# A change to a kernel

A Trainium2 kernel in raw Bass. Each change is traced through the code before it is run; then its result is given, and at the end why.

## The inputs

From the reference program:

~~~python
D_MODEL = 1024
BATCH = 1
SEQ = 512
DEPTH = 2
DEC_BATCH = 1
DEC_SEQ = 32
PAST_LEN = 128
CHUNK = 64
N_EVEN = (DEPTH + 1) // 2
N_ODD = DEPTH // 2
ALPHA = (2 * DEPTH) ** 0.25
BETA = (8 * DEPTH) ** -0.25
LN_EPS = 1e-5
D_MIX = D_MODEL
GLA_HEADS = 4
GLA_DV = D_MIX // 2 // GLA_HEADS
GLA_DK = GLA_DV // 2
GLA_GATE_RANK = 16
GLA_GATE_TAU = 16.0
POOL_GROUPS = 4
POOL_WIDTH = D_MIX // 2
POOL_CH = POOL_WIDTH // POOL_GROUPS
POOL_WINDOWS = (2, 4, 8, 16)
POOL_HIST = 15
D_IN_EVEN = 2 * GLA_HEADS * GLA_DK + 2 * GLA_HEADS * GLA_DV + GLA_GATE_RANK + POOL_WIDTH
MLA_HEADS = 8
MLA_NOPE = 64
MLA_ROPE = 32
MLA_V = 64
MLA_Q_RANK = 256
MLA_KV_RANK = 128
ROPE_THETA = 10000.0
ATTN_Q_BLOCK = 128
MLA_SCALE = (MLA_NOPE + MLA_ROPE) ** -0.5
GMLP_GROUPS = 4
GMLP_WIDTH = D_MIX - MLA_HEADS * MLA_V
GMLP_CH = GMLP_WIDTH // GMLP_GROUPS
GMLP_CHUNK = 128
D_IN_ODD = MLA_Q_RANK + MLA_KV_RANK + MLA_ROPE + 2 * GMLP_WIDTH
N_GROUPS = 4
EXPERTS_PER_GROUP = 8
TOP_K = 2
~~~

The reference program's inputs, by name, type and shape:

~~~text
x_prompt: float32 [1, 512, 1024]
x_sample: float32 [1, 32, 1024]
state_gla: float32 [1, 1, 4, 64, 128]
state_pool: float32 [1, 1, 15, 512]
cache_mla_ckv: float32 [1, 1, 128, 128]
cache_mla_kpe: float32 [1, 1, 128, 32]
w_in_even: float32 [1, 1024, 2064]
w_gate_up: float32 [1, 16, 256]
b_gate: float32 [1, 256]
gla_norm_g: float32 [1, 128]
pool_w: float32 [1, 4, 128, 128]
pool_scale: float32 [1, 512]
w_out_even: float32 [1, 1024, 1024]
w_in_odd: float32 [1, 1024, 1440]
mla_q_norm_g: float32 [1, 256]
mla_w_uq: float32 [1, 256, 768]
mla_kv_norm_g: float32 [1, 128]
mla_w_uk: float32 [1, 128, 512]
mla_w_uv: float32 [1, 128, 512]
gmlp_norm_g: float32 [1, 512]
gmlp_norm_b: float32 [1, 512]
gmlp_ws: float32 [1, 4, 128, 128]
gmlp_bs: float32 [1, 4, 128]
w_out_odd: float32 [1, 1024, 1024]
ln_mix_g: float32 [2, 1024]
ln_mix_b: float32 [2, 1024]
router_group_w: float32 [2, 1024, 4]
router_group_b: float32 [2, 4]
router_expert_w: float32 [2, 1024, 32]
router_expert_b: float32 [2, 32]
expert_w1: float32 [2, 32, 1024, 256]
expert_w3: float32 [2, 32, 1024, 256]
expert_w2: float32 [2, 32, 256, 1024]
ln_ffn_g: float32 [2, 1024]
ln_ffn_b: float32 [2, 1024]
~~~

## The kernel

This version passes the check below. Parts that the changes do not touch are left out, as marked.

~~~python
import concourse.bass as bass
from concourse import mybir
from contextlib import ExitStack
import numpy as np
F32 = mybir.dt.float32
I32 = mybir.dt.int32
U32 = mybir.dt.uint32
ALU = mybir.AluOpType
ACT = mybir.ActivationFunctionType
AX = mybir.AxisListType
P = 128
DM = 1024
KT = DM // P
SEQ, DEC, PAST = 512, 32, 128
TOK = SEQ + DEC
ROWS = [128, 128, 128, 128, 32]
NT = len(ROWS)
DEPTH = 2
ALPHA = float((2 * DEPTH) ** 0.25)
EPS = 1e-5
NE, DE = 32, 256
NG, EPG = 4, 8
SLOTS = 64
OVER = 2 * TOK // SLOTS + 1
MAXB = NE + OVER
EXTRA = [2, 5, 8, 11]
PEELED = 12
BIG = 1e30
HALF = DM // 2
MH, MN, MR, MV = 8, 64, 32, 64
QW, QR = MN + MR, 256
AW, MW = QR + P + MR, 512
SCALE = float((MN + MR) ** -0.5)
GH, GK, GV, GR = 4, 64, 128, 16
# ... lines 35 to 38 left out
def constant_table():
# ... lines 40 to 45 left out
    put(c, "iota", np.tile(np.arange(P)[None, :], (P, 1)))
    put(c, "iota_slot", np.tile((np.arange(P) % SLOTS)[None, :], (P, 1)))
# ... lines 48 to 51 left out
    put(c, "fills", np.tile(np.arange(9)[None, :] * SLOTS, (P, 1)))
    put(c, "pairs", np.tile(np.arange(OVER // 2)[None, :] * 2.0, (P, 1)))
# ... lines 54 to 61 left out
        before = (i[:, None] - P) > (i[None, :] - w)
# ... lines 63 to 84 left out
class Constants:
    def __init__(self, nc, ctx, S, group, name):
        first, width = S.places["group " + group]
        self.places, self.tile = S.places, ctx.enter_context(nc.sbuf_tensor(name, [P, width], F32))
# ... lines 89 to 92 left out
class Stage(ExitStack):
# ... lines 94 to 96 left out
    def sb(self, name, shape, dt=F32):
        return self.enter_context(self.nc.sbuf_tensor(self.prefix + name, shape, dt))
    def sem(self, name):
        self.sems.append(self.nc.alloc_semaphore(self.prefix + "s_" + name))
        return self.sems[-1]
# ... lines 102 to 109 left out
        self.sem, self.n = sem, 0
# ... lines 111 to 158 left out
class Weights(Stage):
    W13, W2 = KT * 2 * DE, 2 * DM
    def __init__(self, nc, S, layer):
        super().__init__(nc, f"w{layer}_")
        self.S, self.layer, self.more = S, layer, None
        self.in13 = [self.sem(f"in13_{j}") for j in range(2 + len(EXTRA))]
        self.in2 = [self.sem(f"in2_{j}") for j in range(2 + len(EXTRA))]
# ... lines 166 to 180 left out
    def load13(self, sp, e, j):
        for i, name in enumerate(("expert_w1", "expert_w3")):
            sp.dma_start(self.w13(j)[:, i, :, :, :], self.S.d[name][self.layer, bass.ds(e, 1), :, :].rearrange("e (h p k) n -> p (e h) k n", h=2, k=4)).then_inc(self.in13[j], 16)
    def load2(self, sp, e, j):
        sp.dma_start(self.w2(j), self.S.d["expert_w2"][self.layer, bass.ds(e, 1), :, :].rearrange("e (p f) n -> p (e f) n", f=2)).then_inc(self.in2[j], 16)
    def load_first(self, sp, places):
        for m in range(PEELED):
            if self.turn[m] == 1 and self.place[m] in places:
                self.load13(sp, m, self.place[m])
                self.load2(sp, m, self.place[m])
def out_products(T, lower, upper, t, catT, wo):
    n = ROWS[t]
    if t < 4:
        for h, bank in enumerate((lower, upper)):
            for k in range(KT):
                mm = T.matmul(bank[0:n, :], catT[:, k, 0:n], wo[:, k, h * HALF:(h + 1) * HALF], start=(k == 0), stop=(k == KT - 1))
    else:
        for k in range(KT):
            for q in range(4):
                mm = T.matmul(lower[DEC * q:DEC * (q + 1), 0:256], catT[:, k, 0:n], wo[:, k, q * 256:(q + 1) * 256], start=(k == 0), stop=(k == KT - 1))
    return mm
def residual(V, lower, upper, t, x_tok, s):
    n = ROWS[t]
    parts = [(lower[0:n, :], HALF), (upper[0:n, :], HALF)] if t < 4 else [(lower[DEC * q:DEC * (q + 1), 0:256], 256) for q in range(4)]
    for i, (y, width) in enumerate(parts):
        cols = slice(i * width, (i + 1) * width)
        ins = V.scalar_tensor_tensor(s[0:n, cols], x_tok[0:n, t, cols], ALPHA, y, ALU.mult, ALU.add)
    return ins
def even_mixer(nc, S, W):
    bank, x_tok, ident = S.bank, S.x_tok, S.ident("ident")
    QK = 2 * GH * GK
    VW = GH * GV
    COLS = [0, QK, QK + VW, QK + 2 * VW + GR]
    GCOL = QK + 2 * VW
    CH = [(0, 64), (64, 128)]
    with Stage(nc, "m0_") as ctx:
        sb, sem = ctx.sb, ctx.sem
        C = Constants(nc, ctx, S, "even", "m0_const")
        w = [S.shared[:, c * KT * 512:(c + 1) * KT * 512].rearrange("p (k n) -> p k n", k=KT) for c in range(4)]
        wg = sb("wg", [P, KT, GR])
        wo = sb("wo", [P, KT, DM])
        xT = sb("xT", [P, KT, TOK])
        gT = sb("gT", [32, TOK])
        wgu = sb("wgu", [GR + 1, GH * GK])
        pw = sb("pw", [P, 4, P])
        pscale = sb("pscale", [P, 4])
        gn = sb("gn", [P, GV])
        hist = sb("hist", [15, 512])
        state = sb("state", [P, 2, 2, GV])
        state_s = sb("state_s", [P, 2, 2, GV])
        qk = sb("qk", [P, 2, QK])
        v = sb("v", [P, 2, VW])
        r = sb("r", [P, 2, VW])
        xp = sb("xp", [P, 3, 512])
        za = sb("za", [P, 256])
        zb = sb("zb", [P, 256])
        la = zb
        bT = sb("bT", [P, 2, P])
        dm_ = sb("dmid", [P, 2, P])
        de = sb("dend", [P, 2, P])
        e1 = sb("e1", [P, 4, 2, P])
        q1 = sb("q1", [P, 2, 2, P])
        k1, k2 = e1[:, 1, :, :], e1[:, 2, :, :]
        q2 = sb("q2", [P, 2, P])
        k2t = sb("k2t", [P, 256])
        sT = sb("sT", [P, GH, P])
        ssq = sb("ssq", [P, GH])
        rs = sb("rs", [P, GH])
        sq = S.shared[:, 4 * KT * 512:4 * KT * 512 + GV]
        co = sb("co", [P, VW])
        er = co
        mixT = sb("mixT", [P, 4, P])
        catT = sb("catT", [P, KT, P])
        s = sb("s", [P, DM])
        ln = Norm(nc, sb, sem, "mix")
        x_in, c_in, g_in, small = sem("x_in"), sem("c_in"), sem("g_in"), sem("small")
        w_in = [sem(f"w_in{c}") for c in range(4)]
        wo_in, st_out = sem("wo_in"), sem("st_out")
        p_xT, a_xT, p_g, a_g = sem("p_xT"), sem("a_xT"), sem("p_g"), sem("a_g")
        p_in, in_sb = sem("p_in"), sem("in_sb")
        p_z, d_la, p_b, d_q, p_s, d_s = sem("p_z"), sem("d_la"), sem("p_b"), sem("d_q"), sem("p_s"), sem("d_s")
        p_k2, a_k2, p_mix, a_mix, p_pool, a_pool = sem("p_k2"), sem("a_k2"), sem("p_mix"), sem("a_mix"), sem("p_pool"), sem("a_pool")
        p_sps, p_oc, d_st, d_o, p_c, a_c = sem("p_sps"), sem("p_oc"), sem("d_st"), sem("d_o"), sem("p_c"), sem("a_c")
        p_y, d_y, a_gate, d_gate, a_exp, d_d, a_sq, d_sq, a_rs = (sem(x) for x in ("p_y", "d_y", "a_gate", "d_gate", "a_exp", "d_d", "a_sq", "d_sq", "a_rs"))
        a_er, d_r, g_r, d_zero = sem("a_er"), sem("d_r"), sem("g_r"), sem("d_zero")
        dch, ach = Chain(sem("d_chain")), Chain(sem("a_chain"))
        NCH = [2, 2, 2, 2, 1]
        CDONE = [0, 2, 4, 6, 8, 9]
        block = ctx.enter_context(nc.Block(no_gpsimd_drain=True))
        D = S.d
        @block.sync
        def _(sp):
            sp.dma_start(x_tok[:, 0:2, :], D["x_prompt"][0, 0:256, :].rearrange("(t p) d -> p t d", p=P)).then_inc(x_in, 16)
            sp.dma_start(S.ident.tile[:], S.ident.source).then_inc(c_in, 16)
            sp.dma_start(x_tok[:, 2:4, :], D["x_prompt"][0, 256:512, :].rearrange("(t p) d -> p t d", p=P)).then_inc(x_in, 16)
            sp.dma_start(x_tok[0:DEC, 4, :], D["x_sample"][0]).then_inc(x_in, 16)
            win = D["w_in_even"][0].rearrange("(k p) n -> p k n", p=P)
            sp.dma_start(wg[:], win[:, :, GCOL:GCOL + GR]).then_inc(g_in, 16)
            for c in range(4):
                sp.dma_start(w[c], win[:, :, COLS[c]:COLS[c] + 512]).then_inc(w_in[c], 16)
            sp.dma_start(wo[:], D["w_out_even"][0].rearrange("(k p) n -> p k n", p=P)).then_inc(wo_in, 16)
            sp.wait_ge(p_in, 4 * NT)
            W.load_first(sp, range(2))
            for t, dst in ((3, S.o["gla_state_prompt"]), (4, S.o["gla_state_sample"])):
                sp.wait_ge(d_st, CDONE[t + 1])
                src = state if t == 3 else state_s
                for h in range(2):
                    sp.dma_start(dst[0, 0].rearrange("(m h) k v -> h k m v", h=2)[h], src[64 * h:64 * h + 64, :, h, :]).then_inc(S.out_done, 16)
            for t in range(NT):
                sp.wait_ge(ln.done, t + 1)
                n = ROWS[t]
                sp.dma_start(S.x_rows.rearrange("(t h) c -> t (h c)", h=2)[t * P:t * P + n, :], x_tok[0:n, t, :]).then_inc(st_out, 16)
            sp.wait_ge(st_out, 16 * NT)
        @block.scalar
        def _(act):
            A = nc.scalar
            def alink(ins):
                act.wait_ge(ach.sem, ach.inc(ins))
            act.dma_start(C.tile[:], C.source).then_inc(small, 16)
            act.dma_start(wgu[0:GR, :], D["w_gate_up"][0]).then_inc(small, 16)
            act.dma_start(wgu[GR:GR + 1, :], D["b_gate"][0:1, :]).then_inc(small, 16)
            act.dma_start(pw[:], D["pool_w"][0].rearrange("g c d -> c g d")).then_inc(small, 16)
            act.dma_start(pscale[:], D["pool_scale"]).then_inc(small, 16)
            act.dma_start(gn[:], D["gla_norm_g"][0:1, :].to_broadcast([P, GV])).then_inc(small, 16)
            act.dma_start(hist[:], D["state_pool"][0, 0]).then_inc(small, 16)
            act.wait_ge(d_zero, 3)
            for h in range(2):
                act.dma_start(state_s[64 * h:64 * h + 64, :, h, :], D["state_gla"][0, 0].rearrange("(m h) k v -> h k m v", h=2)[h]).then_inc(small, 16)
            act.dma_start(ln.g[:], D["ln_mix_g"][0:1, :].to_broadcast([P, DM])).then_inc(small, 16)
            act.dma_start(ln.b[:], D["ln_mix_b"][0:1, :].to_broadcast([P, DM])).then_inc(small, 16)
            for i in range(2 * NT):
                t, h = i // 2, i % 2
                n = ROWS[t]
                act.wait_ge(p_xT, i + 1)
                A.activation(xT[:, 4 * h:4 * h + 4, t * P:t * P + n], bank[i % 4][:].rearrange("p (k n) -> p k n", k=4)[:, :, 0:n], ACT.Copy).then_inc(a_xT, 1)
            act.wait_ge(p_g, 1)
            for h in range(2):
                ins = A.activation(gT[0:GR, h * 272:(h + 1) * 272], bank[4 + h][0:GR, 0:272], ACT.Copy)
            ins.then_inc(a_g, 1)
            def evacuate(t, c):
                n = ROWS[t]
                act.wait_ge(p_in, 4 * t + c + 1)
                if t >= 2:
                    if c == 0:
                        act.wait_ge(p_b, t - 1)
                    elif c == 1:
                        act.wait_ge(p_oc, CDONE[t - 1])
                    elif c == 2:
                        act.wait_ge(d_o, t - 1)
# ... lines 330 to 387 left out
        def _(dve):
            V = nc.vector
# ... lines 390 to 397 left out
            for t, n in enumerate(ROWS):
# ... lines 399 to 455 left out
                dve.wait_ge(p_y, t + 1)
                link(residual(V, bank[2], bank[3], t, x_tok, s))
                dve.sem_inc(d_y, 1)
                ln.vector(dve, t, n, s, x_tok[:, t, :])
        @block.gpsimd
        def _(pool):
            G = nc.gpsimd
            pool.wait_ge(small, 176)
            for t, n in enumerate(ROWS):
                pool.wait_ge(d_r, t + 1)
                G.tensor_tensor(r[0:n, t % 2, :].rearrange("p (h v) -> p h v", h=GH), r[0:n, t % 2, :].rearrange("p (h v) -> p h v", h=GH),
                                gn[0:n, :].unsqueeze(1).to_broadcast([n, GH, GV]), ALU.mult).then_inc(g_r, 1)
                if t >= 3:
                    pool.wait_ge(in_sb, 4 * t + 4)
                    dst = S.o["pool_state_prompt"] if t == 3 else S.o["pool_state_sample"]
                    pool.dma_start(dst[0, 0], xp[n - 15:n, t % 3, :]).then_inc(S.out_pool, 16)
                ln.pool(pool, t, n, s, x_tok[:, t, :])
            pool.wait_ge(ln.done, NT)
            pool.wait_ge(S.out_pool, 32)
        @block.tensor
        def _(pe):
            T = nc.tensor
            pe.wait_ge(c_in, 16)
            for t, n in enumerate(ROWS):
                if t == 0:
                    pe.wait_ge(x_in, 48)
                for h in range(2):
# ... lines 483 to 485 left out
                    for q in range(4):
                        k = 4 * h + q
                        mm = T.transpose(bank[i % 4][:, q * P:q * P + n], x_tok[0:n, t, k * P:(k + 1) * P], ident[0:n, 0:n])
                    mm.then_inc(p_xT, 1)
            pe.wait_ge(a_xT, 2 * NT)
# ... lines 491 to 516 left out
            for t, n in enumerate(ROWS):
# ... lines 518 to 591 left out
                pe.wait_ge(a_c, t + 1)
                pe.wait_ge(wo_in, 16)
                if t >= 1:
                    pe.wait_ge(d_y, t)
                mm = out_products(T, bank[2], bank[3], t, catT, wo)
                mm.then_inc(p_y, 1)
def odd_mixer(nc, S, W):
    bank, x_tok, ident, D = S.bank, S.x_tok, S.ident("ident"), S.d
    KEYS = SEQ + PAST + DEC
    FIRST, FW = [0, AW, AW + MW], [AW, MW, MW]
    KPOS = [0, 128, 256, 384, SEQ + PAST]
    with Stage(nc, "m1_") as ctx:
        sb = ctx.sb
        qT = sb("qT", [P, MH, TOK])
        kT = sb("kT", [P, MH, KEYS])
        val = sb("val", [P, NT + 1, MH * MV])
        u = sb("u", [P, NT, MW])
        with Stage(nc, "m1w_") as wc, ExitStack() as inner:
# ... lines 610 to 617 left out
            combine(nc, S, 0, (xT, load_w))
            pc = inner.enter_context(Stage(nc, "m1p_"))
            pb, sem = pc.sb, pc.sem
            C = Constants(nc, pc, S, "rope", "m1_const")
# ... lines 622 to 655 left out
            dch, ach, gch = Chain(sem("d_chain")), Chain(sem("a_chain")), Chain(sem("g_chain"))
            block = pc.enter_context(nc.Block(no_gpsimd_drain=True))
            @block.sync
            def _(sp):
                for t, n in enumerate(ROWS):
                    sp.wait_ge(d_n, t + 1)
                    sp.wait_ge(d_kpe, t + 1)
                    part = (lambda a: a[0, 0, t * P:t * P + n, :]) if t < 4 else (lambda a: a[0, 0])
                    which = "prompt" if t < 4 else "sample"
                    sp.dma_start(part(S.o["mla_ckv_" + which]), ckvn[0:n, t, :]).then_inc(S.out_done, 16)
                    sp.dma_start(part(S.o["mla_kpe_" + which]), kst[0:n, t, MN:QW]).then_inc(S.out_done, 16)
                sp.wait_ge(g_vn, NT)
                sp.dma_start(S.o["gmlp_v_sample"][0, 0], gv[0:DEC, (NT - 1) % 2, :]).then_inc(S.out_done, 16)
                sp.wait_ge(S.out_done, S.OUT_ODD)
            @block.scalar
            def _(act):
                A = nc.scalar
# ... lines 673 to 750 left out
            def _(dve):
                V = nc.vector
# ... lines 753 to 817 left out
            def _(pool):
                G = nc.gpsimd
                G.memset(qT[QW:P, :, :], 0.0).then_inc(g_zero, 1)
                G.memset(kT[QW:P, :, :], 0.0).then_inc(g_zero, 1)
                pool.wait_ge(g_zero, 2)
                pool.wait_ge(small, 128)
                for t, n in enumerate(ROWS):
                    i = t % 2
                    pool.wait_ge(d_vs, t + 1)
                    pool.wait_ge(gch.sem, gch.inc(G.tensor_tensor(gv[0:n, i, :], gv[0:n, i, :], vg[0:n, :], ALU.mult)))
                    G.tensor_tensor(gv[0:n, i, :], gv[0:n, i, :], vb[0:n, :], ALU.add).then_inc(g_vn, 1)
                pool.wait_ge(g_vn, NT)
            @block.tensor
            def _(pe):
                T = nc.tensor
# ... lines 833 to 892 left out
                        pe.wait_ge(a_qT, t)
                    for h in range(MH):
                        mm = T.transpose(bank[6 + h // 4][0:QW, (h % 4) * P:(h % 4) * P + n], qr[0:n, h, :], ident[0:n, 0:n])
                    mm.then_inc(p_qT, 1)
                pe.wait_ge(cache_in, 32)
                pe.wait_ge(d_val, NT)
                small_transposes(NT, PAST, False)
                pe.wait_ge(d_val, NT + 1)
                pe.wait_ge(in_sb, 3 * NT)
                for i in range(8):
                    pair, part = i // 2, i % 2
                    keys = slice(0, SEQ) if part == 0 else slice(SEQ, KEYS)
                    if i >= 4:
                        pe.wait_ge(a_k, i - 3)
                    if i == 3:
                        pe.wait_ge(d_val, NT + 2)
                    if i == 2:
                        pe.wait_ge(d_gated, NT)
                    T.matmul(bank[i % 4][:, 0:keys.stop - keys.start], wuk[:, pair * P:(pair + 1) * P], ckvT[:, keys], start=True, stop=True).then_inc(p_k, 1)
                pe.wait_ge(a_qT, NT)
                for i, (at, rows) in enumerate([(0, P), (128, P), (256, P), (384, P), (SEQ, PAST), (SEQ + PAST, DEC)]):
                    if i >= 4:
                        pe.wait_ge(d_val, NT + 2 + i - 3)
                    T.matmul(bank[4 + i % 4][0:rows, :], ckvT[:, at:at + rows], wuv[:], start=True, stop=True).then_inc(p_val, 1)
        with Stage(nc, "m1a_") as ac:
            ab, sem = ac.sb, ac.sem
            wo = ab("wo", [P, KT, DM])
            pr = ab("pr", [P, 3, SEQ])
            pT = ab("pT", [P, 4, 4, P])
            mx = ab("mx", [P, 3])
            nb = ab("nb", [P, 3])
            den = ab("den", [P, 3])
            diag = ab("diag", [P, 3, P])
            free = S.shared[:, 2 * (W.W13 + W.W2):]
            catT, s = free[:, 0:KT * P].rearrange("p (k n) -> p k n", k=KT), free[:, KT * P:KT * P + DM]
            ln = Norm(nc, ab, sem, "mix")
            wo_in, ln_in, st_out = sem("wo_in"), sem("ln_in"), sem("st_out")
            p_s, d_nb, a_p, d_den, g_diag, p_pT, d_pT, p_o, a_o, p_c, a_c, p_y, d_y = (
                sem(x) for x in ("p_s", "d_nb", "a_p", "d_den", "g_diag", "p_pT", "d_pT", "p_o", "a_o", "p_c", "a_c", "p_y", "d_y"))
            dch = Chain(sem("d_chain"))
            items = [(t, h) for t in range(NT) for h in range(MH)]
            KB = [[(k, k * P, P) for k in range(t + 1)] for t in range(4)] + [[(4, SEQ, PAST), (5, SEQ + PAST, DEC)]]
            WIDTH = [sum(r for _, _, r in b) for b in KB]
            OUT_AT = 2
            LN_AT = OUT_AT + 2
            N_ITEMS = len(items)
            def tile_before(i, head):
                t, h = items[i]
                return t - 1 if t >= 1 and h == head else None
            block = ac.enter_context(nc.Block(no_gpsimd_drain=True))
            @block.sync
            def _(sp):
                sp.dma_start(wo[:], D["w_out_odd"][0].rearrange("(k p) n -> p k n", p=P)).then_inc(wo_in, 16)
                sp.dma_start(ln.g[:], D["ln_mix_g"][1:2, :].to_broadcast([P, DM])).then_inc(ln_in, 16)
                sp.dma_start(ln.b[:], D["ln_mix_b"][1:2, :].to_broadcast([P, DM])).then_inc(ln_in, 16)
                W.load_first(sp, range(2))
                for t, n in enumerate(ROWS):
                    sp.wait_ge(ln.done, t + 1)
                    sp.dma_start(S.x_rows.rearrange("(t h) c -> t (h c)", h=2)[t * P:t * P + n, :], x_tok[0:n, t, :]).then_inc(st_out, 16)
                sp.wait_ge(st_out, 16 * NT)
            @block.tensor
            def _(pe):
                T = nc.tensor
                def scores(i):
                    t, h = items[i]
                    n, first = ROWS[t], KB[t][0][1]
                    if i >= 3:
                        pe.wait_ge(a_p, i - 2)
                    T.matmul(bank[i % 3][0:n, 0:WIDTH[t]], qT[:, h, t * P:t * P + n], kT[:, h, first:first + WIDTH[t]], start=True, stop=True).then_inc(p_s, 1)
                def turn(i):
                    t, h = items[i]
                    n = ROWS[t]
                    pe.wait_ge(g_diag, i + 1)
                    if i >= 2:
                        pe.wait_ge(d_pT, i - 1)
                    for b, (_, at, rows) in enumerate(KB[t]):
                        mm = T.matmul(bank[3 + i % 2][0:rows, b * P:b * P + n], pr[0:n, i % 3, b * P:b * P + rows], diag[0:n, i % 3, 0:n],
                                      start=(b == 0), stop=(b == len(KB[t]) - 1), skip_group_check=True)
                    mm.then_inc(p_pT, 1)
                def weigh(pair):
                    t, h = items[2 * pair]
                    n = ROWS[t]
                    pe.wait_ge(d_pT, 2 * pair + 2)
                    if h == 0 and t >= 1:
                        pe.wait_ge(a_o, t)
                    for b, (slot, _, rows) in enumerate(KB[t]):
                        for e in range(2):
                            mm = T.matmul(bank[5][MV * e:MV * (e + 1), h // 2 * P:h // 2 * P + n], val[0:rows, slot, (h + e) * MV:(h + e + 1) * MV],
                                          pT[0:rows, (2 * pair + e) % 4, b, 0:n], start=(h == 0 and b == 0), stop=(h == MH - 2 and b == len(KB[t]) - 1),
                                          skip_group_check=True)
                    mm.then_inc(p_o, 1)
                def output(t):
                    n = ROWS[t]
                    if t >= 1:
                        pe.wait_ge(d_y, t)
                    else:
                        pe.wait_ge(wo_in, 16)
                    for k in range(4):
                        mm = T.transpose(bank[6][:, k * P:k * P + n], u[0:n, t, k * P:(k + 1) * P], ident[0:n, 0:n])
                    mm.then_inc(p_c, 1)
                    pe.wait_ge(a_o, t + 1)
                    pe.wait_ge(a_c, t + 1)
                    mm = out_products(T, bank[6], bank[7], t, catT, wo)
                    mm.then_inc(p_y, 1)
                scores(0)
                scores(1)
                for i in range(N_ITEMS):
                    if i + 2 < N_ITEMS:
                        scores(i + 2)
                    if i >= 2 and i % 2 == 0:
                        weigh(i // 2 - 1)
                    turn(i)
                    if tile_before(i, OUT_AT) is not None:
                        output(tile_before(i, OUT_AT))
                weigh(N_ITEMS // 2 - 1)
                output(NT - 1)
            @block.scalar
            def _(act):
                A = nc.scalar
                def heads(t):
                    act.wait_ge(p_o, MH // 2 * (t + 1))
                    if t >= 1:
                        act.wait_ge(p_y, t)
                    n = ROWS[t]
                    A.activation(catT[:, 0:4, 0:n], bank[5][:].rearrange("p (k n) -> p k n", k=4)[:, :, 0:n], ACT.Copy).then_inc(a_o, 1)
                def gated(t):
                    n = ROWS[t]
                    act.wait_ge(p_c, t + 1)
                    A.activation(catT[:, 4:8, 0:n], bank[6][:].rearrange("p (k n) -> p k n", k=4)[:, :, 0:n], ACT.Copy).then_inc(a_c, 1)
                for i, (t, h) in enumerate(items):
                    n = ROWS[t]
                    act.wait_ge(d_nb, i + 1)
                    if i >= 3:
                        act.wait_ge(p_pT, i - 2)
                        act.wait_ge(d_den, i - 2)
                    A.activation(pr[0:n, i % 3, 0:WIDTH[t]], bank[i % 3][0:n, 0:WIDTH[t]], ACT.Exp, bias=nb[0:n, i % 3:i % 3 + 1], scale=SCALE,
                                 accum_out=den[0:n, i % 3:i % 3 + 1]).then_inc(a_p, 1)
                    if tile_before(i, 1) is not None:
                        heads(t - 1)
                    if tile_before(i, OUT_AT) is not None:
                        gated(t - 1)
                    if tile_before(i, LN_AT + 1) is not None:
                        ln.scalar(act, t - 1, ROWS[t - 1])
                heads(NT - 1)
                gated(NT - 1)
                ln.scalar(act, NT - 1, DEC)
            @block.vector
            def _(dve):
                V = nc.vector
                def link(ins):
                    dve.wait_ge(dch.sem, dch.inc(ins))
                def maximum(i):
                    t, h = items[i]
                    n, j = ROWS[t], i % 3
                    dve.wait_ge(p_s, i + 1)
                    if t < 4:
                        link(V.memset(bank[j][0:64, WIDTH[t] - 64:WIDTH[t]], -BIG))
                    if i >= 3:
                        dve.wait_ge(a_p, i - 2)
                    link(V.reduce_max(mx[0:n, j:j + 1], bank[j][0:n, 0:WIDTH[t]], AX.X))
                    V.tensor_scalar(nb[0:n, j:j + 1], mx[0:n, j:j + 1], -SCALE, None, ALU.mult).then_inc(d_nb, 1)
                def denominator(i):
                    n, j = ROWS[items[i][0]], i % 3
                    dve.wait_ge(a_p, i + 1)
                    V.reciprocal(den[0:n, j:j + 1], den[0:n, j:j + 1]).then_inc(d_den, 1)
                def turned(i):
                    t, h = items[i]
                    n = ROWS[t]
                    dve.wait_ge(p_pT, i + 1)
                    if i >= 4:
                        dve.wait_ge(p_o, i // 2 - 1)
                    if t < 4:
                        V.tensor_copy(pT[:, i % 4, 0:t + 1, 0:n], bank[3 + i % 2][:].rearrange("p (b n) -> p b n", b=4)[:, 0:t + 1, 0:n]).then_inc(d_pT, 1)
                    else:
                        V.tensor_copy(pT[:, i % 4, 0, 0:n], bank[3 + i % 2][:, 0:n])
                        V.tensor_copy(pT[0:DEC, i % 4, 1, 0:n], bank[3 + i % 2][0:DEC, P:P + n]).then_inc(d_pT, 1)
                def output(t):
                    n = ROWS[t]
                    dve.wait_ge(p_y, t + 1)
                    if t >= 1:
                        dve.wait_ge(ln.done, t)
                    link(residual(V, bank[6], bank[7], t, x_tok, s))
                    dve.sem_inc(d_y, 1)
                dve.wait_ge(ln_in, 32)
                maximum(0)
                maximum(1)
                denominator(0)
                for i in range(N_ITEMS):
                    t, h = items[i]
                    if tile_before(i, OUT_AT + 1) is not None:
                        output(t - 1)
                    if i + 2 < N_ITEMS:
                        maximum(i + 2)
                    turned(i)
                    if i + 1 < N_ITEMS:
                        denominator(i + 1)
                    if tile_before(i, LN_AT) is not None:
                        ln.statistics(dve, t - 1, ROWS[t - 1], s)
                    if tile_before(i, LN_AT + 1) is not None:
                        ln.centre(dve, t - 1, ROWS[t - 1], s)
                    if tile_before(i, LN_AT + 3) is not None:
                        ln.finish(dve, t - 1, ROWS[t - 1], s, x_tok[:, t - 1, :])
                output(NT - 1)
                ln.vector(dve, NT - 1, DEC, s, x_tok[:, NT - 1, :])
            @block.gpsimd
            def _(pool):
                pool.wait_ge(ln_in, 32)
                for i, (t, h) in enumerate(items):
                    n, j = ROWS[t], i % 3
                    pool.wait_ge(d_den, i + 1)
                    if i >= 3:
                        pool.wait_ge(p_pT, i - 2)
                    nc.gpsimd.tensor_scalar(diag[0:n, j, 0:n], ident[0:n, 0:n], den[0:n, j:j + 1], None, ALU.mult).then_inc(g_diag, 1)
                pool.wait_ge(ln.done, NT)
def moe(nc, S, W):
    bank, x_tok, ident, gates = S.bank, S.x_tok, S.ident("ident"), S.gates
    layer, place, turn = W.layer, W.place, W.turn
    L = f"l{layer}_"
    with Stage(nc, L) as ctx:
        sb = ctx.sb
        W.more = sb("more", [P, len(EXTRA) * (W.W13 + W.W2)])
        meta = sb("meta", [1, 64], I32)
        gidx = sb("gidx", [P, MAXB + 2], I32)
        sidx = sb("sidx", [P, MAXB + 2], I32)
        with Stage(nc, L) as rc:
            rb, rs = rc.sb, rc.sem
            C = Constants(nc, rc, S, "route", L + "const")
            xT = S.shared[:, 2 * (W.W13 + W.W2):2 * (W.W13 + W.W2) + KT * TOK].rearrange("p (k n) -> p k n", k=KT)
            wr = rb("r_w", [P, KT, NG + NE])
            bias = rb("r_b", [P, NG + NE])
            lT = rb("r_lT", [NG + NE, TOK])
            lg = rb("r_lg", [P, NT, NG + NE])
            g8 = rb("r_g8", [P, NT, 8])
            gm = rb("r_gm", [P, NT, 8])
            gi = rb("r_gi", [P, NT, 8], U32)
            gsel = rb("r_gsel", [P, NT])
            pen = rb("r_pen", [P, NT, NG])
            em = rb("r_em", [P, NT, NE])
            ev = rb("r_ev", [P, NT, 8])
            ei = rb("r_ei", [P, NT, 8], U32)
            esel = rb("r_esel", [P, NT, 2])
            ge = rb("r_ge", [P, NT, NG])
            gp = rb("r_gp", [P, NT])
# ... lines 1136 to 1139 left out
            A = rb("r_A", [P, NT, NE])
# ... lines 1141 to 1169 left out
            a_ready, dch = rs("a_ready"), Chain(rs("d_chain"))
            block = rc.enter_context(nc.Block(no_gpsimd_drain=True))
            @block.sync
            def _(sp):
                sp.dma_start(C.tile[:], C.source).then_inc(w_in, 16)
                sp.dma_start(wr[:, :, 0:NG], S.d["router_group_w"][layer].rearrange("(k p) n -> p k n", p=P)).then_inc(w_in, 16)
                sp.dma_start(wr[:, :, NG:], S.d["router_expert_w"][layer].rearrange("(k p) n -> p k n", p=P)).then_inc(w_in, 16)
                sp.dma_start(bias[:, 0:NG], S.d["router_group_b"][layer:layer + 1, :].to_broadcast([P, NG])).then_inc(w_in, 16)
                sp.dma_start(bias[:, NG:], S.d["router_expert_b"][layer:layer + 1, :].to_broadcast([P, NE])).then_inc(w_in, 16)
                W.load_first(sp, range(2, 2 + len(EXTRA)))
            @block.tensor
            def _(pe):
                for t, n in enumerate(ROWS):
                    for h in range(2):
                        i = 2 * t + h
                        if i >= 4:
                            pe.wait_ge(a_xT, i - 3)
                        for q in range(4):
                            k = 4 * h + q
                            mm = nc.tensor.transpose(bank[i % 4][:, q * P:q * P + n], x_tok[0:n, t, k * P:(k + 1) * P], ident[0:n, 0:n])
                        mm.then_inc(p_tr, 1)
                pe.wait_ge(a_xT, 2 * NT)
                pe.wait_ge(w_in, 80)
                for h in range(2):
                    for k in range(KT):
                        mm = nc.tensor.matmul(bank[4 + h][0:NG + NE, 0:TOK // 2], wr[:, k, :], xT[:, k, h * (TOK // 2):(h + 1) * (TOK // 2)],
                                              start=(k == 0), stop=(k == KT - 1))
                    mm.then_inc(p_log, 1)
                pe.wait_ge(d_lT, 2)
                for t, n in enumerate(ROWS):
                    mm = nc.tensor.transpose(bank[6][0:n, t * 36:(t + 1) * 36], lT[:, t * P:t * P + n], ident[0:36, 0:36])
                mm.then_inc(p_lg, 1)
                pe.wait_ge(d_ready, 1)
                nc.tensor.matmul(bank[0][:, 0:NT * NE], C("tri_strict"), A[:].rearrange("p t e -> p (t e)"), start=True, stop=False)
                mm = nc.tensor.matmul(bank[0][:, 0:NT * NE], C("ones"), pre[:, 0:NT, :].rearrange("p t e -> p (t e)"), start=False, stop=True)
                mm = nc.tensor.matmul(bank[1][0:NE, 0:1], pre[:, NT, :], C("ones")[:, 0:1], start=True, stop=True)
                mm.then_inc(p_ready, 1)
                pe.wait_ge(d_ready, 2)
                nc.tensor.matmul(bank[2][:, 0:NE], nblkb[:], C("tri_strict")[0:NE, 0:NE], start=True, stop=True)
                nc.tensor.matmul(bank[3][0:NE, 0:1], C("tri_incl")[0:NE, 0:NE], nblk[:], start=True, stop=True).then_inc(p_ready, 1)
                pe.wait_ge(d_ready, 3)
                nc.tensor.matmul(bank[4][0:1, 0:OVER], C("ones")[0:NE, 0:1], cmpb[:], start=True, stop=True).then_inc(p_ready, 1)
                pe.wait_ge(d_ready, 4)
                for i in range(2 * NT):
                    mm = nc.tensor.matmul(bank[5][:, 0:MAXB], ohp[:, i, :], val[:, i, :], start=(i == 0), stop=(i == 2 * NT - 1))
                mm.then_inc(p_ready, 1)
            @block.scalar
            def _(act):
                for i in range(2 * NT):
                    t, h = i // 2, i % 2
                    n = ROWS[t]
                    act.wait_ge(p_tr, i + 1)
                    nc.scalar.activation(xT[:, 4 * h:4 * h + 4, t * P:t * P + n],
                                         bank[i % 4][:].rearrange("p (k n) -> p k n", k=4)[:, :, 0:n], ACT.Copy).then_inc(a_xT, 1)
                act.wait_ge(a_ready, 1)
                nc.scalar.activation(ge[:], ge[:], ACT.Exp).then_inc(p_lg, 1)
                nc.scalar.activation(ed[:], dv[:], ACT.Exp).then_inc(p_lg, 1)
            @block.vector
            def _(dve):
                V = nc.vector
# ... lines 1230 to 1330 left out
        with Stage(nc, L) as ec:
# ... lines 1332 to 1339 left out
            ysb = eb("e_y", [P, 2, HALF])
            gcur = eb("e_gcur", [P, 2], I32)
            scur = eb("e_scur", [P, 2], I32)
            xg_in = [es(f"xg_in{j}") for j in range(2)]
            y_out = [es(f"y_out{j}") for j in range(2)]
            xT_ps, xT_sb, h_ps, h_up, h_sum = es("xT_ps"), es("xT_sb"), es("h_ps"), es("h_up"), es("h_sum")
            h_sil, hid_sb, hT_ps, hT_sb, y_ps, y_sb = es("h_sil"), es("hid_sb"), es("hT_ps"), es("hT_sb"), es("y_ps"), es("y_sb")
            xg_zero, going, g_cp, s_cp = es("xg_zero"), es("going"), es("g_cp"), es("s_cp")
            block = ec.enter_context(nc.Block(no_gpsimd_drain=True))
            @block.sync
            def _(sp):
                last = {j: j for j in range(2)}
                for m in range(PEELED):
                    if turn[m] > 1:
                        j = place[m]
                        sp.wait_ge(h_ps, last[j] + 1)
                        W.load13(sp, m, j)
                        sp.wait_ge(y_ps, last[j] + 1)
                        W.load2(sp, m, j)
                    if m not in EXTRA:
                        last[place[m]] = m
                def next_load(b, j, done):
                    sp.wait_ge(h_ps, done)
                    e = sp.value_load(meta[0:1, bass.ds(b + j, 1)], min_val=0, max_val=NE - 1)
                    W.load13(sp, e, j)
                    sp.wait_ge(y_ps, done)
                    W.load2(sp, e, j)
                for j in range(2):
                    next_load(PEELED, j, last[j] + 1)
                tail = sp.value_load(meta[0:1, MAXB:MAXB + 1], min_val=NE - 4, max_val=MAXB - 4)
                with sp.Fori(PEELED + 2, tail + 4, 2) as b:
                    for j in range(2):
                        next_load(b, j, b + j - 1)
            @block.gpsimd
            def _(pool):
                tail = pool.value_load(meta[0:1, MAXB:MAXB + 1], min_val=NE - 4, max_val=MAXB - 4)
                nc.gpsimd.memset(xg[:], 0.0).then_inc(xg_zero, 1)
                pool.wait_ge(xg_zero, 1)
                nc.gpsimd.memset(gcur[:], 0).then_inc(xT_ps, 2)
                gather_bound, scatter_bound = pool.to_reg(2 * TOK - 1), pool.to_reg(4 * TOK - 1)
                def gather(b, j):
                    m = b + j
                    pool.wait_ge(xT_ps, m + 1)
                    nc.gpsimd.tensor_copy(gcur[:, j:j + 1], gidx[:, bass.ds(m, 1)]).then_inc(g_cp, 1)
                    pool.wait_ge(g_cp, m + 1)
                    pool.sem_inc(going, 1)
                    nc.gpsimd.indirect_dma_start(
                        out=xg[:, j, :], out_offset=None, in_=S.x_rows,
                        in_offset=bass.IndirectOffsetOnAxis(ap=gcur[:, j:j + 1].bitcast(U32), axis=0),
                        bounds_check=gather_bound, oob_is_err=False).then_inc(xg_in[j], 16)
                def scatter(b, j, first=False):
                    m = b + j
                    if not first:
                        pool.wait_ge(y_out[j], b * 8)
                    nc.gpsimd.tensor_copy(scur[:, j:j + 1], sidx[:, bass.ds(m, 1)]).then_inc(s_cp, 1)
                    pool.wait_ge(s_cp, m + 1)
                    pool.wait_ge(y_sb, m + 3)
                    pool.sem_inc(going, 1)
                    nc.gpsimd.indirect_dma_start(
                        out=S.y_rows, out_offset=bass.IndirectOffsetOnAxis(ap=scur[:, j:j + 1].bitcast(U32), axis=0),
                        in_=ysb[:, j, :], in_offset=None,
                        bounds_check=scatter_bound, oob_is_err=False).then_inc(y_out[j], 16)
                gather(0, 0)
                gather(0, 1)
                gather(2, 0)
                gather(2, 1)
                scatter(0, 0, first=True)
                gather(4, 0)
                scatter(0, 1, first=True)
                with pool.Fori(2, tail, 2) as b:
                    gather(b + 2, 1)
                    scatter(b, 0)
                    gather(b + 4, 0)
                    scatter(b, 1)
                gather(tail + 2, 1)
                scatter(tail, 0)
                scatter(tail, 1)
                for j in range(2):
                    scatter(tail + 2, j)
                for j in range(2):
                    pool.wait_ge(y_out[j], tail * 8 + 32)
# ... lines 1421 to 1481 left out
            def _(act):
                tail = act.value_load(meta[0:1, MAXB:MAXB + 1], min_val=NE - 4, max_val=MAXB - 4)
                def x_copy(b, j):
                    act.wait_ge(xT_ps, b + j + 3)
                    nc.scalar.activation(xTs[:, j, :, :].rearrange("p k n -> p (k n)"), bank[j][:], ACT.Copy).then_inc(xT_sb, 1)
                def hidden(b, j):
                    m = b + j
                    act.wait_ge(h_ps, m + 1)
                    nc.scalar.activation(up[:, j, :], bank[2 + j][SLOTS:P, :], ACT.Copy).then_inc(h_up, 1)
                    act.wait_ge(h_sum, m + 3)
                    nc.scalar.activation(sil[:, j, :], hsum[:, j, 0:DE], ACT.Silu).then_inc(h_sil, 1)
                x_copy(0, 0)
                x_copy(0, 1)
                hidden(0, 0)
                with act.Fori(0, tail + 2, 2) as b:
                    hidden(b, 1)
                    x_copy(b + 2, 0)
                    hidden(b + 2, 0)
                    x_copy(b + 2, 1)
                hidden(tail + 2, 1)
            @block.vector
            def _(dve):
                tail = dve.value_load(meta[0:1, MAXB:MAXB + 1], min_val=NE - 4, max_val=MAXB - 4)
                nc.vector.memset(hsum[:, 0, 0:1], 0.0).then_inc(h_sum, 2)
                nc.vector.memset(ysb[:, 0, 0:1], 0.0).then_inc(y_sb, 2)
                dve.wait_ge(h_sum, 2)
                dve.wait_ge(y_sb, 2)
                def hidden(b, j):
                    m = b + j
                    dve.wait_ge(h_up, m + 1)
                    nc.vector.tensor_tensor(hsum[:, j, :], bank[2 + j][0:SLOTS, :], up[:, j, :], ALU.add).then_inc(h_sum, 1)
                    dve.wait_ge(h_sil, m + 1)
                    nc.vector.tensor_tensor(hid[:, j, :], sil[:, j, :], hsum[:, j, DE:2 * DE], ALU.mult).then_inc(hid_sb, 1)
                def hid_copy(b, j):
                    dve.wait_ge(hT_ps, b + j + 1)
                    nc.vector.tensor_copy(hidT[:, j, :, :].rearrange("p f n -> p (f n)"), bank[4 + j][:, 0:P]).then_inc(hT_sb, 1)
                def y_copy(b, j, first=False):
                    dve.wait_ge(y_ps, b + j + 1)
                    if not first:
                        dve.wait_ge(y_out[j], b * 8)
                    nc.vector.tensor_copy(ysb[:, j, :], bank[6 + j][:]).then_inc(y_sb, 1)
                def pair(b, first=False):
                    hid_copy(b, 0)
                    hidden(b, 1)
                    y_copy(b, 0, first)
                    hid_copy(b, 1)
                    hidden(b + 2, 0)
                    y_copy(b, 1, first)
                hidden(0, 0)
                pair(0, first=True)
                with dve.Fori(2, tail + 2, 2) as b:
                    pair(b)
                hid_copy(tail + 2, 0)
                hidden(tail + 2, 1)
                y_copy(tail + 2, 0)
                hid_copy(tail + 2, 1)
                y_copy(tail + 2, 1)
def combine(nc, S, layer, turned=None):
    bank, x_tok, ident, gates = S.bank, S.x_tok, S.ident("ident"), S.gates
    with Stage(nc, f"c{layer}_") as cc:
        cb, cs = cc.sb, cc.sem
# ... lines 1543 to 1546 left out
        ln_w, summed, first, p_xT, a_xT = cs("ln_w"), cs("summed"), cs("first"), cs("p_xT"), cs("a_xT")
        block = cc.enter_context(nc.Block(no_gpsimd_drain=True))
        @block.sync
        def _(sp):
            for t, n in enumerate(ROWS):
                if t >= 3:
                    sp.wait_ge(summed, t - 2)
                sp.dma_start(yin[0:n, t % 3, :, :], S.y_pairs[t * P:t * P + n, :, :]).then_inc(y_in[t % 3], 16)
                if t == 0:
                    sp.dma_start(ln.g[:], S.d["ln_ffn_g"][layer:layer + 1, :].to_broadcast([P, DM])).then_inc(ln_w, 16)
                    sp.dma_start(ln.b[:], S.d["ln_ffn_b"][layer:layer + 1, :].to_broadcast([P, DM])).then_inc(ln_w, 16)
            if turned:
                turned[1](sp)
            if layer == DEPTH - 1:
                for t, n in enumerate(ROWS):
                    sp.wait_ge(ln.done, t + 1)
                    dst = S.o["y_prompt"][0, t * P:t * P + n, :] if t < 4 else S.o["y_sample"][0, :, :]
                    sp.dma_start(dst, x_tok[0:n, t, :]).then_inc(S.out_done, 16)
        @block.scalar
        def _(act):
            A = nc.scalar
            def weigh(t):
                n = ROWS[t]
                act.wait_ge(y_in[t % 3], 16 * (t // 3 + 1))
                if t >= 2:
                    act.wait_ge(ln.done, t - 1)
                A.activation(s[0:n, t % 2, :], yin[0:n, t % 3, 0, :], ACT.Copy, scale=gates[0:n, t, 0:1]).then_inc(first, 1)
            def turn(t):
                n = ROWS[t]
                for h in range(2):
                    act.wait_ge(p_xT, 2 * t + h + 1)
                    A.activation(turned[0][:, 4 * h:4 * h + 4, t * P:t * P + n],
                                 bank[(2 * t + h) % 4][:].rearrange("p (k n) -> p k n", k=4)[:, :, 0:n], ACT.Copy).then_inc(a_xT, 1)
            weigh(0)
            weigh(1)
            for t, n in enumerate(ROWS):
                ln.scalar(act, t, n)
                if turned and t >= 1:
                    turn(t - 1)
                if t + 2 < NT:
                    weigh(t + 2)
            if turned:
                turn(NT - 1)
        @block.vector
        def _(dve):
            V = nc.vector
            for t, n in enumerate(ROWS):
                src = s[0:n, t % 2, :]
                dve.wait_ge(y_in[t % 3], 16 * (t // 3 + 1))
                dve.wait_ge(first, t + 1)
                ln.link(dve, V.scalar_tensor_tensor(src, yin[0:n, t % 3, 1, :], gates[0:n, t, 1:2], src, ALU.mult, ALU.add))
                dve.sem_inc(summed, 1)
                ln.link(dve, V.scalar_tensor_tensor(src, x_tok[0:n, t, :], ALPHA, src, ALU.mult, ALU.add))
                if t == 0:
                    dve.wait_ge(ln_w, 32)
                ln.vector(dve, t, n, s[:, t % 2, :], x_tok[:, t, :])
        @block.gpsimd
        def _(pool):
            pool.wait_ge(ln_w, 32)
            for t, n in enumerate(ROWS):
                ln.pool(pool, t, n, s[:, t % 2, :], x_tok[:, t, :])
            pool.wait_ge(ln.done, NT)
        @block.tensor
        def _(pe):
            if turned:
                for t, n in enumerate(ROWS):
                    pe.wait_ge(ln.done, t + 1)
                    for h in range(2):
                        i = 2 * t + h
                        if i >= 4:
                            pe.wait_ge(a_xT, i - 3)
                        for q in range(4):
                            k = 4 * h + q
                            mm = nc.tensor.transpose(bank[i % 4][:, q * P:q * P + n], x_tok[0:n, t, k * P:(k + 1) * P], ident[0:n, 0:n])
                        mm.then_inc(p_xT, 1)
def stream_step(nc, d, o, places):
    with ExitStack() as ctx:
        S = State()
        S.d, S.o, S.places = d, o, places
        S.x_tok = ctx.enter_context(nc.sbuf_tensor("x_tok", [P, NT, DM], F32))
        S.ident = Constants(nc, ctx, S, "all", "ident")
        S.bank = [ctx.enter_context(nc.psum_tensor(f"bank{i}", [P, 512], F32)) for i in range(8)]
        S.shared = ctx.enter_context(nc.sbuf_tensor("shared", [P, max(4 * KT * 512, 2 * (Weights.W13 + Weights.W2) + KT * TOK)], F32))
        S.gates = ctx.enter_context(nc.sbuf_tensor("gates", [P, NT, 2], F32))
        S.out_done = ctx.enter_context(nc.semaphore("out_done"))
        S.out_pool = ctx.enter_context(nc.semaphore("out_pool"))
        S.x_rows = nc.dram_tensor("x_rows", [2 * TOK, HALF], F32, kind="Internal").ap()
        S.y_rows = nc.dram_tensor("y_rows", [4 * TOK, HALF], F32, kind="Internal").ap()
        S.y_pairs = S.y_rows.rearrange("(t k h) c -> t k (h c)", k=2, h=2)
        S.OUT_ODD = 16 * (4 + 2 * NT + 1)
        with Weights(nc, S, 0) as W:
            even_mixer(nc, S, W)
            moe(nc, S, W)
        with Weights(nc, S, 1) as W:
            odd_mixer(nc, S, W)
            moe(nc, S, W)
            combine(nc, S, 1)
        with nc.Block(no_gpsimd_drain=True) as block:
            @block.sync
            def _(sp):
                sp.wait_ge(S.out_done, S.OUT_ODD + 16 * NT)
                sp.wait_ge(S.out_pool, 32)
class State:
    pass
_OUTS = [("y_prompt", (1, SEQ, DM)), ("y_sample", (1, DEC, DM)),
         ("gla_state_prompt", (1, 1, GH, GK, GV)), ("gla_state_sample", (1, 1, GH, GK, GV)),
         ("pool_state_prompt", (1, 1, 15, 512)), ("pool_state_sample", (1, 1, 15, 512)),
         ("mla_ckv_prompt", (1, 1, SEQ, P)), ("mla_ckv_sample", (1, 1, DEC, P)),
         ("mla_kpe_prompt", (1, 1, SEQ, MR)), ("mla_kpe_sample", (1, 1, DEC, MR)),
         ("gmlp_v_sample", (1, 1, DEC, MW))]
def kernel(**inputs):
    import numpy as _np
    import concourse.bacc as _bacc
    from concourse import mybir as _mybir
    from concourse.bass_utils import run_bass_kernel_spmd as _run
    table, places = constant_table()
    laid = {name: _np.ascontiguousarray(a) for name, a in inputs.items()}
    laid["pool_scale"] = _np.ascontiguousarray(_np.asarray(inputs["pool_scale"]).reshape(4, P).T)
    laid["gmlp_bs"] = _np.ascontiguousarray(_np.asarray(inputs["gmlp_bs"])[0].T)
    laid["constants"] = table
    nc = _bacc.Bacc("TRN2", target_bir_lowering=False, num_devices=1)
    arrays, d, o = {}, {}, {}
    for name, a in laid.items():
        arrays[f"in_{name}"] = a
        d[name] = nc.dram_tensor(f"in_{name}", a.shape, _mybir.dt.from_np(a.dtype), kind="ExternalInput").ap()
    for name, shape in _OUTS:
        o[name] = nc.dram_tensor(f"out_{name}", shape, F32, kind="ExternalOutput").ap()
# ... lines 1674 to 1677 left out
~~~

## The check

Each version is built for the chip and then run in the instruction-level simulator with its race detector on. The run must end, and the outputs must be finite and agree with the reference within bounds. A version can fail by a data race, a semaphore race, a deadlock, NaN or inf, wrong values, a read of memory that it has not written, or a refusal by the build. The simulator fills memory that was never written with NaN and refuses most reads of bytes that still belong to an earlier tile.

## Change 1, to the kernel above

~~~diff
--- before.py
+++ after.py
@@ -255,7 +255,7 @@
         ln = Norm(nc, sb, sem, "mix")
         x_in, c_in, g_in, small = sem("x_in"), sem("c_in"), sem("g_in"), sem("small")
         w_in = [sem(f"w_in{c}") for c in range(4)]
-        wo_in, st_out = sem("wo_in"), sem("st_out")
+        wo_in = sem("wo_in")
         p_xT, a_xT, p_g, a_g = sem("p_xT"), sem("a_xT"), sem("p_g"), sem("a_g")
         p_in, in_sb = sem("p_in"), sem("in_sb")
         p_z, d_la, p_b, d_q, p_s, d_s = sem("p_z"), sem("d_la"), sem("p_b"), sem("d_q"), sem("p_s"), sem("d_s")
@@ -289,8 +289,7 @@
             for t in range(NT):
                 sp.wait_ge(ln.done, t + 1)
                 n = ROWS[t]
-                sp.dma_start(S.x_rows.rearrange("(t h) c -> t (h c)", h=2)[t * P:t * P + n, :], x_tok[0:n, t, :]).then_inc(st_out, 16)
-            sp.wait_ge(st_out, 16 * NT)
+                sp.dma_start(S.x_rows.rearrange("(t h) c -> t (h c)", h=2)[t * P:t * P + n, :], x_tok[0:n, t, :]).then_inc(S.x_stored, 16)
         @block.scalar
         def _(act):
             A = nc.scalar
@@ -926,7 +925,7 @@
             free = S.shared[:, 2 * (W.W13 + W.W2):]
             catT, s = free[:, 0:KT * P].rearrange("p (k n) -> p k n", k=KT), free[:, KT * P:KT * P + DM]
             ln = Norm(nc, ab, sem, "mix")
-            wo_in, ln_in, st_out = sem("wo_in"), sem("ln_in"), sem("st_out")
+            wo_in, ln_in = sem("wo_in"), sem("ln_in")
             p_s, d_nb, a_p, d_den, g_diag, p_pT, d_pT, p_o, a_o, p_c, a_c, p_y, d_y = (
                 sem(x) for x in ("p_s", "d_nb", "a_p", "d_den", "g_diag", "p_pT", "d_pT", "p_o", "a_o", "p_c", "a_c", "p_y", "d_y"))
             dch = Chain(sem("d_chain"))
@@ -942,14 +941,13 @@
             block = ac.enter_context(nc.Block(no_gpsimd_drain=True))
             @block.sync
             def _(sp):
-                sp.dma_start(wo[:], D["w_out_odd"][0].rearrange("(k p) n -> p k n", p=P)).then_inc(wo_in, 16)
                 sp.dma_start(ln.g[:], D["ln_mix_g"][1:2, :].to_broadcast([P, DM])).then_inc(ln_in, 16)
                 sp.dma_start(ln.b[:], D["ln_mix_b"][1:2, :].to_broadcast([P, DM])).then_inc(ln_in, 16)
+                sp.dma_start(wo[:], D["w_out_odd"][0].rearrange("(k p) n -> p k n", p=P)).then_inc(wo_in, 16)
                 W.load_first(sp, range(2))
                 for t, n in enumerate(ROWS):
                     sp.wait_ge(ln.done, t + 1)
-                    sp.dma_start(S.x_rows.rearrange("(t h) c -> t (h c)", h=2)[t * P:t * P + n, :], x_tok[0:n, t, :]).then_inc(st_out, 16)
-                sp.wait_ge(st_out, 16 * NT)
+                    sp.dma_start(S.x_rows.rearrange("(t h) c -> t (h c)", h=2)[t * P:t * P + n, :], x_tok[0:n, t, :]).then_inc(S.x_stored, 16)
             @block.tensor
             def _(pe):
                 T = nc.tensor
@@ -1073,7 +1071,6 @@
                         dve.wait_ge(ln.done, t)
                     link(residual(V, bank[6], bank[7], t, x_tok, s))
                     dve.sem_inc(d_y, 1)
-                dve.wait_ge(ln_in, 32)
                 maximum(0)
                 maximum(1)
                 denominator(0)
@@ -1089,6 +1086,8 @@
                     if tile_before(i, LN_AT) is not None:
                         ln.statistics(dve, t - 1, ROWS[t - 1], s)
                     if tile_before(i, LN_AT + 1) is not None:
+                        if t == 1:
+                            dve.wait_ge(ln_in, 32)
                         ln.centre(dve, t - 1, ROWS[t - 1], s)
                     if tile_before(i, LN_AT + 3) is not None:
                         ln.finish(dve, t - 1, ROWS[t - 1], s, x_tok[:, t - 1, :])
@@ -1096,7 +1095,6 @@
                 ln.vector(dve, NT - 1, DEC, s, x_tok[:, NT - 1, :])
             @block.gpsimd
             def _(pool):
-                pool.wait_ge(ln_in, 32)
                 for i, (t, h) in enumerate(items):
                     n, j = ROWS[t], i % 3
                     pool.wait_ge(d_den, i + 1)
@@ -1373,6 +1371,7 @@
             @block.gpsimd
             def _(pool):
                 tail = pool.value_load(meta[0:1, MAXB:MAXB + 1], min_val=NE - 4, max_val=MAXB - 4)
+                pool.wait_ge(S.x_stored, 16 * NT * (layer + 1))
                 nc.gpsimd.memset(xg[:], 0.0).then_inc(xg_zero, 1)
                 pool.wait_ge(xg_zero, 1)
                 nc.gpsimd.memset(gcur[:], 0).then_inc(xT_ps, 2)
@@ -1629,6 +1628,7 @@
         S.shared = ctx.enter_context(nc.sbuf_tensor("shared", [P, max(4 * KT * 512, 2 * (Weights.W13 + Weights.W2) + KT * TOK)], F32))
         S.gates = ctx.enter_context(nc.sbuf_tensor("gates", [P, NT, 2], F32))
         S.out_done = ctx.enter_context(nc.semaphore("out_done"))
+        S.x_stored = ctx.enter_context(nc.semaphore("x_stored"))
         S.out_pool = ctx.enter_context(nc.semaphore("out_pool"))
         S.x_rows = nc.dram_tensor("x_rows", [2 * TOK, HALF], F32, kind="Internal").ap()
         S.y_rows = nc.dram_tensor("y_rows", [4 * TOK, HALF], F32, kind="Internal").ap()
~~~

### Trace

1. The diff, hunk by hunk.
 - `even_mixer` semaphores: `st_out` goes, `wo_in` stays.
 - `even_mixer` sync: five `x_rows` stores now increment `S.x_stored`; the closing wait for 80 goes.
 - `odd_mixer` attention semaphores: `st_out` goes.
 - Attention sync: the `wo` load moves behind the `ln.g` and `ln.b` loads; five stores increment `S.x_stored`; the closing wait goes.
 - Attention vector: the opening `dve.wait_ge(ln_in, 32)` goes.
 - Attention vector loop: that wait returns before `ln.centre`, when `t == 1`.
 - Attention gpsimd: `pool.wait_ge(ln_in, 32)` goes.
 - `moe` expert gpsimd: `pool.wait_ge(S.x_stored, 16 * NT * (layer + 1))` is added after the `tail` load.
 - `stream_step`: `S.x_stored` is created.

2. Is the name ready before use? `S.x_stored` is entered in `stream_step` ahead of `with Weights(nc, S, 0)`, so both mixers and both `moe` calls find it. It lives in the outer `ExitStack`, as `out_done` does, and is not in any Stage's `sems` list. Two stage semaphores go and one lasting one comes, which leaves no pressure on the 256 that the Trainium skill's overview gives. No `st_out` is left in the printed code.

3. Counts. NT = 5 and each store adds 16. Layer 0: 16, 32, 48, 64, 80 when complete; the pool waits for 16·5·1 = 80. Layer 1: five more, 160; the pool waits for 16·5·2 = 160. Could several stores in flight on one semaphore satisfy the wait early? The Trainium skill's DMA page warns that an intermediate value does not tell which bytes have landed. Here 80 is the sum of every increment issued so far, so no subset reaches it. An increment from layer 1 cannot help the layer 0 wait: those stores stand in the attention block, after the layer 0 `moe` whose pool program contains that wait. The same holds for 160, the total of all ten.

4. Who reads `S.x_rows`? Its printed reader is the gather, `in_=S.x_rows`, issued on gpsimd. The first, `gather(0, 0)`, comes after the added wait in the same program, and all later gathers follow it. The preceding memset of `xg` and the `gcur` memset do not touch DRAM. The wait is before the increment `xT_ps` by 2, so the other expert engines start later; can that close a cycle? The ten stores depend on `ln.done` in the earlier block only, and were already issued when that block ended. Nothing in the expert block is needed to finish them, so no cycle forms.

5. The removed closing wait also protected the stores' source, `x_tok`. A store may still be reading `x_tok[0:n, t, :]` while the routing block runs. Printed routing code reads `x_tok` through transposes (`nc.tensor.transpose(..., x_tok[0:n, t, ...]`); read against read is harmless. Lines 1230 to 1330 of the vector program are left out, and no printed line there writes `x_tok`. The next printed writer is `combine`, in its `ln.vector` and `ln.pool` calls. For layer 0 it runs inside `odd_mixer`, after `moe`; the expert block's pool has by then passed 80. The end of that block must order the pool against the other engines: before the change the sync engine's `st_out` wait reached the pool's gathers through just such a block end, so that ordering is in use already. For layer 1, `combine(nc, S, 1)` follows the wait for 160 in the same way.

6. Could layer 1's stores overwrite `x_rows` while layer 0's gathers still read? Those gathers feed `xg`, and the pool ends by waiting for `y_out` at `tail * 8 + 32` on both slots, which comes after the scatters of the products. The block ends intervene before the attention stores. That order does not depend on `st_out`.

7. Other stage memory: do the unfinished stores touch SBUF that is released at stage exit? Their source is `x_tok` and their destination a DRAM tensor, both owned by `stream_step`. The released `wo`, `ln.g` and `ln.b` are different DMAs: `wo` is waited for by the tensor engine (`pe.wait_ge(wo_in, 16)` in `output(0)`), and the other two by the vector engine, as the next step shows. None is left open.

8. The moved `ln_in` wait. OUT_AT = 2, LN_AT = 4. `tile_before(i, 5)` first holds at i = 13, that is t = 1, h = 5, and there `t == 1` is true, so the wait is made exactly once, before `ln.centre` of tile 0. Both loads add 16; 32 needs both. Vector work before it: `maximum`, `denominator`, `turned`, `output(0)` at i = 11, and `ln.statistics` at i = 12. The first four use banks, `mx`, `nb`, `den`, `pT`, `x_tok` and `s`, never `ln.g` or `ln.b`. The bodies of `statistics`, `centre`, `finish` and `scalar` are left out. The call `ln.statistics(dve, t - 1, ROWS[t - 1], s)` is given `s` only, and nothing printed shows it, or `ln.scalar`, reading the scale or shift. `finish` at h = 7 and the final `ln.vector` follow the wait in program order.

9. The pool's removed wait: its loop does `diag = ident * den` under `d_den`, plus the final `ln.done` wait. No use of `ln.g` or `ln.b` appears, so nothing there needed 32. `ident` and `den` keep their own waits.

10. Reordered loads on sync: `ln.g`, `ln.b`, `wo`, then `load_first`. Each has its own destination, and `wo_in` and `ln_in` are separate semaphores, so order among them carries no meaning. Sync itself waits only at `ln.done`, after issuing all of them, so the later vector wait cannot starve.

11. Weighing. The riskiest new access is the gather from `x_rows` with stores possibly still flying; `pool.wait_ge(S.x_stored, 16 * NT * (layer + 1))` closes it at the full totals 80 and 160. The overwrite of `x_tok` by `combine` is closed by the same wait followed by the block's end. The residue is the unseen body of `ln.statistics` and `ln.scalar`, with no printed sign of a fault. The forecast is that the version will pass.

Verdict before the run: it passes the check (chance of passing: 92 in 100).

### Result

The version failed with a data race.

~~~text
RaceCondition: Single-core race (core 0)
WRITE(l0_more) without proper synchronization with prior op READ(m0_state_s) that updates out_done to 48, but this WRITE only waited on out_done >= 0. Both are SDMA packets (numbered per (queue, engine) ring, over the whole run, in the order their producers registered them): prior is packets on HWDGE queue of SP (qSPDynamicHW) engines 0,1,2,3,4,5,6,7,8,9,10,11,12,13,14,15 (#18 on engine 0); current is packets on HWDGE queue of SP (qSPDynamicHW) engines 0,1,2,3,4,5,6,7,8,9,10,11,12,13,14,15 (#38 on engine 0): the two DMAs spray these bytes over their engines differently (or the simulator does n [cut]
Prior Instruction I-73 :  SP DMACopy wait:S[m0_s_d_st]>=9 out=[dt.float32@out_gla_state_sample_set:[[128, 64], [16384, 2], [1, 128]]] in=[dt.float32@m0_state_s_set:[[512, 64], [256, 2], [1, 128]]] queue=qSPDynamicHW mode=Copy oob_is_err=True cce_op=AluOpType.bypass single_packet=False ant_dge_precooked=False  update:S[out_done]+=16
Current Instruction I-1472 :  SP DMACopy out=[dt.float32@l0_more_set+16384:[[24576, 128], [1, 2048]]] in=[dt.float32@in_expert_w2_set+2097152:[[2048, 128], [1, 2048]]] queue=qSPDynamicHW mode=Copy oob_is_err=True cce_op=AluOpType.bypass single_packet=False ant_dge_precooked=True  update:S[w0_s_in2_4]+=16
~~~

## Trying a fix

The message's prior READ is the `gla_state_sample` store of `h = 0` from `state_s`: four state stores raise `out_done` to 16, 32, 48 and 64, and this one makes 48. Its WRITE is `load_first` in the routing block: `in2[4]` is place 4, expert 8, in `more`, likely on the bytes that `state_s` gave back. Before the change, the `st_out` wait covered this by accident: the `x_rows` stores follow on the same rings, where a later packet's write comes after an earlier packet's read. Deleting `sp.wait_ge(st_out, 16 * NT)` in `even_mixer` set the fault off; step 7 overlooked these sources. All four reads must end before the stage's memory goes: wait for 64 at the end of its sync program, which guards every later user of those bytes. Attention sync issues no store from stage memory.

~~~diff
--- before.py
+++ after.py
@@ -291,4 +291,5 @@
                 n = ROWS[t]
                 sp.dma_start(S.x_rows.rearrange("(t h) c -> t (h c)", h=2)[t * P:t * P + n, :], x_tok[0:n, t, :]).then_inc(S.x_stored, 16)
+            sp.wait_ge(S.out_done, 16 * 4)
         @block.scalar
         def _(act):
~~~

The wait takes the full total of the four state stores, 64, so `state` and `state_s` have both been read before the block ends. `OUT_ODD` counts the same four. The next printed increments of `out_done` come in `odd_mixer`, after this wait, so none can fill it early, and all four are already issued, so it cannot starve. The `x_rows` stores stay open until the pool's wait. What remains is the left-out bodies of `Norm` around the moved `ln_in` wait. Chance of passing: 90 in 100.

The patched version passed the check.

The run confirms that the wait for 64 cures the fault; the patched version was not run on a chip. The new stage end gives up only the overlap of the four state stores with what follows the block; the `x_rows` stores may still run on until the pool's wait. No other printed place needs the same mend. The pass also covers the moved `ln_in` wait, but no run tested that alone.

## Why change 1 failed

The rule, from the Trainium skill's DMA page: on one ring a later completion means that earlier reads there have finished, but nothing orders DMAs across the 16 engines. The removed wait relied on the first half; the weight load puts partitions 0 to 63 on engines 0 to 7, while the state store reads them over all 16, and so it meets the second. The pool's wait for `x_stored` does not precede that load. On a chip the overwrite is therefore possible; that it happens is not run.

The trace in hindsight. Step 7 went wrong. It asked whether "the unfinished stores touch SBUF that is released at stage exit", looked only at the `x_rows` stores and three loads, and ended "None is left open". It assumed that the deleted wait guarded only the DMAs that incremented `st_out`.

Just above the hunk, `state` and `state_s`, made by `sb` in the `m0_` stage, are stored under `S.out_done`. In the failing version the first printed wait on it is `sp.wait_ge(S.out_done, S.OUT_ODD)` in `odd_mixer`, after the layer 0 `moe`. Listing every DMA of the block with its wait would have shown the gap.

Step 5 used the pool's wait to guard `combine`, which holds, but the routing block's loads are issued earlier. Steps 3 and 8 count correctly. Step 11 repeats the omission of step 7: it leaves only the unseen bodies of `ln.statistics` and `ln.scalar` as residue.

To carry over. When a change removes a DMA completion wait, list every DMA issued earlier on that queue whose buffers are later freed or written again, under whatever semaphore, and find the wait, or the order within one ring, that covers each before the memory is reused.
